# A change to a kernel

A Trainium2 kernel in raw Bass. Each change is traced through the code before it is run; then its result is given, and at the end why.

## The inputs

From the reference program:

~~~python
D_MODEL = 2048
BATCH = 1
SEQ = 512
DEPTH = 1
PLE_DIM = 256
D_CONV = D_MODEL // 2
CONV_K = 3
D_REC = D_MODEL // 2
HG_HEAD_DIM = 128
HG_HEADS = D_REC // HG_HEAD_DIM
HG_VDIM = D_REC // HG_HEADS
CHUNK = 64
EPS = 1e-6
LB_FLOOR = 1e-30
IN_SPLITS = [D_CONV, D_CONV, D_CONV, D_CONV,
             D_REC, D_REC, D_REC, D_REC,
             D_MODEL, D_MODEL]
IN_COLS = sum(IN_SPLITS)
ATTN_WIDTH = D_MODEL // 2
HEAD_DIM_ATTN = 128
N_HEADS_ATTN = ATTN_WIDTH // HEAD_DIM_ATTN
DILATION_PATTERNS = ((128, 1), (512, 4), (2048, 16))
RET_WIDTH = D_MODEL // 2
N_HEADS_RET = 4
RET_V_DIM = RET_WIDTH // N_HEADS_RET
RET_QK_DIM = RET_V_DIM // 2
RET_CHUNK = 128
MIX_WIDTH = ATTN_WIDTH + RET_WIDTH
IN_SPLIT_SIZES = (ATTN_WIDTH, ATTN_WIDTH, ATTN_WIDTH, ATTN_WIDTH,
                  N_HEADS_RET * RET_QK_DIM, N_HEADS_RET * RET_QK_DIM, RET_WIDTH, RET_WIDTH)
IN_PROJ_WIDTH = sum(IN_SPLIT_SIZES)
NORM_EPS = 1e-6
MASK_VALUE = -1e30
_drawn_inputs = setup_inputs
def setup_inputs(seed=0):
    out = dict(first_inputs(seed))
    for name, value in second_inputs(seed + 1).items():
        if name != "x":
            out[name + "_2"] = value
    return out
def setup_inputs(seed=0):
    import zlib
    import numpy as np
    out = dict(_drawn_inputs(seed))
    spreads = {}
    factors = {'norm_mix_g': 3.964,
     'hg_norm_g': 8.0,
     'ple_norm_g': 8.0,
     'final_norm_g': 2.703,
     'norm_gain_2': 8.0,
     'b_ada_2': 3.572,
     'final_gain_2': 2.844}
    for name, (base, spread) in spreads.items():
        noise = np.random.default_rng([zlib.crc32(name.encode()), seed]).standard_normal(out[name].shape)
        drawn = base * np.exp(spread * noise) if base else spread * noise
        out[name] = __import__('jax').numpy.asarray(drawn.astype(out[name].dtype))
    for name, factor in factors.items():
        out[name] = (out[name] * factor).astype(out[name].dtype)
    return out
~~~

## The kernel

This version passes the check below. Parts that the changes do not touch are left out, as marked.

~~~python
from collections import deque
import numpy as np
import concourse.bass as bass
from concourse import mybir
F32 = mybir.dt.float32
F32R = mybir.dt.float32r
F16 = mybir.dt.float16
U16 = mybir.dt.uint16
ALU = mybir.AluOpType
ACT = mybir.ActivationFunctionType
S = 512
D = 2048
EPS = 1e-6
LB_FLOOR = 1e-30
LN_SCALE = 1e15
TOEP = 896
LNEXP = "natural_log_exp_and_others"
SIG = "sigmoid_and_others"
NRAW, NSPL = 4, 3
AHEAD = 2
NDENSE = 6
SCALE = 128.0 ** -0.5
VEC = {}
# ... lines 24 to 28 left out
NVEC = _at
class Signal:
    def __init__(self, nc, name, by=1):
        self.sem, self.by, self.n, self.at = nc.alloc_semaphore(name), by, 0, {}
    def step(self, *events):
        self.n += self.by
        for e in events:
            assert e not in self.at, e
            self.at[e] = self.n
        return self.by
class Engine:
    def __init__(self, e):
        self.e, self.met, self.table = e, {}, None
    def wait_ge(self, signal, value):
        if self.met.get(signal, 0) < value:
            self.e.wait_ge(signal.sem, value)
            self.met[signal] = value
    def use(self, table):
        if table != self.table:
            self.e.preload_act_table_set(table)
            self.table = table
# ... lines 50 to 66 left out
def to_pause(part):
    answer = None
    while True:
        try:
            q = part.send(answer)
        except StopIteration:
            return False
        if q is None:
            return True
        answer = yield q
def idle(n):
    for _ in range(n):
        yield
class Turns:
    def __init__(self):
        self.chores, self.specials, self.pace, self.owed = deque(), deque(), 1.0, 0.0
    def piece(self, queue):
        while queue:
            if (yield from to_pause(queue[0])):
                return
            queue.popleft()
    def after_step(self):
        yield from self.piece(self.chores)
        self.owed += self.pace
        while self.owed >= 1:
            self.owed -= 1
            yield from self.piece(self.specials)
    def finish(self, queue):
        while queue:
            yield from self.piece(queue)
class Feed:
    def __init__(self, part):
        self.part, self.n = part, 0
    def upto(self, n):
        while self.n < n:
            self.n += 1
            yield from to_pause(self.part)
GROUPS = []
# ... lines 105 to 107 left out
    def add(name, w, row0, nk, col0):
        GROUPS.append((name, w, row0, nk, col0))
# ... lines 110 to 135 left out
NK = {name: nk for name, _, _, nk, _ in GROUPS}
FIRST = {}
UNITS = []
# ... lines 139 to 143 left out
KORDER = list(range(8, 16)) + list(range(8))
def hi_upto(n, k):
    return min(n + AHEAD if n or k else 0, len(UNITS) - 1) + 1
def lo_upto(n, k):
    return min(hi_upto(n, k), n + AHEAD + k % 2 if n else 3)
def load_upto(n, k):
    return min(lo_upto(n, k) + NRAW, len(UNITS))
def feed_upto(k, nk, ahead):
    return min((k if k < 2 else k - k % 2 + 1) + 1 + ahead, nk)
def build(nc, xT, pT, vec, logits, cst, masks, ident, w_in, w_a, w_b, w_o, w_gate, w_proj,
          w_ada, w_in2, w_out2, out):
    weights = {"w_in": w_in, "w_a": w_a, "w_b": w_b, "w_o": w_o, "w_gate": w_gate, "w_proj": w_proj,
               "w_in2": w_in2, "w_out2": w_out2}
    T, A, V, G, Y = (Engine(e) for e in (nc.tensor, nc.scalar, nc.vector, nc.gpsimd, nc.sync))
    base = 16512
    def sb(name, shape, dt, at):
        return nc.alloc_sbuf_tensor_at(name, [128] + shape, dt, offset=base + at)
    RAW = sb("RAW", [NRAW, 2, 512], F32, 0)
    WH = sb("WH", [NSPL, 2, 512], F32R, 16384)
    WL = sb("WL", [NSPL, 2, 512], F32R, 28672)
    XH = sb("XH", [16, 512], F32R, 40960)
    XL = sb("XL", [16, 512], F32R, 73728)
    C0 = 106496
    ONES = sb("ONES", [128], F32, C0)
    IDN = sb("IDN", [128], F32, C0 + 512)
    MASK = sb("MASK", [8, 128], U16, C0 + 1024)
    VV = sb("V", [NVEC], F32, C0 + 3072)
    MOD = sb("MOD", [48], F32, C0 + 3072 + 4 * NVEC)
    SM = sb("SM", [96], F32, C0 + 3264 + 4 * NVEC)
    LOGI = sb("LOGI", [8], F32, C0 + 3648 + 4 * NVEC)
    W0 = C0 + 3680 + 4 * NVEC
    def vcol(name, j):
        a, w = VEC[name]
        assert j < w
        return VV[:, a + j:a + j + 1]
    def vall(name):
        a, w = VEC[name]
        return VV[:, a:a + w]
    bank = [nc.alloc_psum_tensor(f"bank{i}", [128, 512], F32) for i in range(8)]
    dense = Signal(nc, "dense_matmuls")
    side = Signal(nc, "side_matmuls")
    hi = Signal(nc, "weights_hi")
    lo = Signal(nc, "weights_lo")
    xhi = Signal(nc, "operand_hi")
    xlo = Signal(nc, "operand_lo")
    ev_a = Signal(nc, "bank_read_by_act")
    ev_d = Signal(nc, "bank_read_by_dve")
    act = Signal(nc, "act_work")
    dve = Signal(nc, "dve_work")
    pool = Signal(nc, "pool_work")
    raw = [Signal(nc, f"raw{i}", 16) for i in range(NRAW)]
    ld = {name: Signal(nc, f"load_{name}", 16) for name in
          ("vec", "log", "idn", "msk", "x0", "x1", "x3", "x6", "x10", "xt0", "xt1", "xt2", "xt3", "p", "cst",
           "ada0", "ada1", "ada2", "x3_0", "x3_1", "x3_2", "x3_3")}
    stored = Signal(nc, "out_stored", 16)
    spilled = Signal(nc, "x3_spilled", 16)
    age = list(range(8))
    held = {b: None for b in range(8)}
    banks = {}
    shared = [False]
    def take(n, low, high):
        got = [b for b in age if shared[0] or low <= b < high][:n]
        for b in got:
            age.remove(b)
            age.append(b)
        return got
    def special_bank(key, by, event):
        b = take(1, NDENSE, 8)[0]
        banks[key] = b
        was, held[b] = held[b], (by, event)
        return bank[b], was
    def free_by(name):
        return ev_a if name[0] in ("iv", "cg", "ga", "gb", "proj", "gate", "qr", "kr", "vr", "qa", "ka", "va") else ev_d
    pe_turns, act_turns, dve_turns, sp_turns = Turns(), Turns(), Turns(), Turns()
    def pe_dense(name, xh, xl, ready, swap=False, kmap=None, fed=False, halves=False):
# ... lines 219 to 224 left out
        for k in range(nk):
# ... lines 226 to 231 left out
            for q, i in work:
                kk = kmap[q] if kmap else q
                b = mine[i]
                c = slice(i * 128, i * 128 + 128)
                if swap:
                    pairs = [(xh[:, kk, c], WH[:, s, q % 2]), (xl[:, kk, c], WH[:, s, q % 2]),
                             (xh[:, kk, c], WL[:, s, q % 2])]
                else:
                    pairs = [(WH[:, s, q % 2, c], xh[:, kk]), (WH[:, s, q % 2, c], xl[:, kk]),
                             (WL[:, s, q % 2, c], xh[:, kk])]
                for j, (l, r) in enumerate(pairs):
                    if j == 0:
                        T.wait_ge(hi, (yield hi, n))
                        T.wait_ge(xhi, (yield xhi, (ready, kk)))
                        T.wait_ge(xlo, (yield xlo, (ready, kk)))
                        if q == 0 and gone[i]:
                            T.wait_ge(gone[i][0], (yield gone[i]))
                    if j == 2:
                        T.wait_ge(lo, (yield lo, n))
                    first, final = q == 0 and j == 0, q == nk - 1 and j == 2
                    if halves:
                        nc.tensor.matmul(bank[b][:, 0:256], l, r[:, 0:256], start=first, stop=final,
                                         skip_group_check=True)
                        ins = nc.tensor.matmul(bank[b][:, 256:512], l, r[:, 256:512], start=False, stop=final,
                                               skip_group_check=True)
                    else:
                        ins = nc.tensor.matmul(bank[b][:, :], l, r, start=first, stop=final)
                    done = [(name, i)] * (j == 2 and q == nk - 1)
                    done += [("unit", n)] * (j == 2 and k % 2 == 1 and (q, i) == work[-1])
                    if done:
                        ins.then_inc(dense.sem, dense.step(*done))
            yield from pe_turns.after_step()
    made = {"hi": 0, "lo": 0, "load": 0}
    def act_dense(name, feed=None, ahead=2):
        for k in range(NK[name]):
            n = FIRST[name] + k // 2
            while made["hi"] < hi_upto(n, k):
                m = made["hi"]
                made["hi"] += 1
                A.wait_ge(raw[m % NRAW], (yield raw[m % NRAW], m))
                if m >= NSPL:
                    A.wait_ge(dense, (yield dense, ("unit", m - NSPL)))
                nc.scalar.copy(WH[:, m % NSPL], RAW[:, m % NRAW]).then_inc(hi.sem, hi.step(m))
            if feed:
                yield from feed.upto(feed_upto(k, NK[name], ahead))
            yield from act_turns.after_step()
    def dve_dense(name, feed=None, ahead=2):
        for k in range(NK[name]):
            n = FIRST[name] + k // 2
            while made["lo"] < lo_upto(n, k):
                m = made["lo"]
                made["lo"] += 1
                V.wait_ge(hi, (yield hi, m))
                if m >= NSPL:
                    V.wait_ge(dense, (yield dense, ("unit", m - NSPL)))
                nc.vector.tensor_tensor(WL[:, m % NSPL], RAW[:, m % NRAW], WH[:, m % NSPL].bitcast(F32),
                                        ALU.subtract).then_inc(lo.sem, lo.step(m))
            if feed:
                yield from feed.upto(feed_upto(k, NK[name], ahead))
            yield from dve_turns.after_step()
    def load_unit():
        m = made["load"]
        made["load"] += 1
        w, row, col = UNITS[m]
        if m >= NRAW:
            Y.wait_ge(lo, (yield lo, m - NRAW))
        nc.sync.dma_start(RAW[:, m % NRAW], weights[w][row:row + 256, col:col + 512]
                          .rearrange("(k p) n -> p k n", p=128)
                          ).then_inc(raw[m % NRAW].sem, raw[m % NRAW].step(m))
    def sp_dense(name):
        for k in range(NK[name]):
            n = FIRST[name] + k // 2
            while made["load"] < load_upto(n, k):
                yield from load_unit()
            yield from sp_turns.after_step()
    def ones_sum(out, src, event=None, start=True, stop=True):
        ins = nc.tensor.matmul(out[:, :], ONES[:, :], src, start=start, stop=stop)
        if event:
            ins.then_inc(side.sem, side.step(event))
    def rsqrt_act(key, m, y):
        A.wait_ge(dve, (yield dve, (key, "m")))
        A.use(LNEXP)
        nc.scalar.activation(y, m, ACT.Ln).then_inc(act.sem, act.step((key, "ln")))
        A.wait_ge(act, (yield act, (key, "ln")))
        nc.scalar.activation(y, y, ACT.Exp, scale=-0.5).then_inc(act.sem, act.step((key, "y")))
    def rsqrt_dve(key, scale, m, y, t, eps=EPS):
        V.wait_ge(side, (yield side, (key, "sum")))
        nc.vector.tensor_scalar(m, bank[banks[key]][:, :], scale, eps, ALU.mult, ALU.add
                                ).then_inc(dve.sem, dve.step((key, "m")))
        V.wait_ge(act, (yield act, (key, "y")))
        nc.vector.tensor_tensor(t, y, y, ALU.mult).then_inc(dve.sem, dve.step((key, "t0")))
        V.wait_ge(dve, (yield dve, (key, "t0")))
        nc.vector.scalar_tensor_tensor(out=t, in0=t, scalar=-0.5, in1=m, op0=ALU.mult, op1=ALU.mult
                                       ).then_inc(dve.sem, dve.step((key, "t")))
        V.wait_ge(dve, (yield dve, (key, "t")))
        nc.vector.scalar_tensor_tensor(out=y, in0=t, scalar=1.5, in1=y, op0=ALU.add, op1=ALU.mult
                                       ).then_inc(dve.sem, dve.step((key, "r")))
    X0 = sb("X0", [16, 512], F32, W0)
    XH1 = sb("XH1", [16, 512], F32R, W0 + 32768)
    XL1 = sb("XL1", [16, 512], F32R, W0 + 65536)
    R0 = sb("R0", [512], F32, W0 + 98304)
    SC = sb("SC", [5, 512], F32, 73728 + 11 * 2048)
    xv = xT.rearrange("(k p) s -> p k s", p=128)
    XLOADS = ([0], [1, 2], [3, 4, 5], [6, 7, 8, 9], [10, 11, 12, 13, 14, 15])
    xload = {k: ld[f"x{ks[0]}"] for ks in XLOADS for k in ks}
    LBV, T8, A8, L1P, OML = (SM[:, 8 * i:8 * i + 8] for i in range(5))
    NA8 = SM[:, 40:48]
    LF = sb("LF", [4, 512], F32, W0)
    KK = sb("KK", [4, 512], F32, W0 + 8192)
    Q = sb("Q", [4, 512], F32, W0 + 16384)
    VN = sb("VN", [4, 512], F32, W0 + 24576)
    O = sb("O", [8, 512], F32, W0 + 32768)
    YA = sb("YA", [8, 512], F32, W0 + 49152)
    CGB = sb("CGB", [4, 514], F32, W0 + 65536)
    RR = sb("RR", [512], F32, W0 + 73760)
    EE = sb("EE", [2, 512], F32, W0 + 75808)
    XX = sb("XX", [2, 512], F32, W0 + 79904)
    AT = sb("AT", [2560], F32, W0 + 84000)
    TMP = sb("TMP", [2, 512], F32, W0 + 92192)
    ATD = AT[:, :].rearrange("p (c x) -> p c x", x=640)[:, :, 0:128]
    CH = [slice(128 * c, 128 * c + 128) for c in range(4)]
    def feed_raw_act():
        A.wait_ge(ld["vec"], (yield ld["vec"], 0))
        for k in range(16):
            A.wait_ge(xload[k], (yield xload[k], 0))
            nc.scalar.activation(XH1[:, k], X0[:, k], ACT.Copy, scale=vcol("mix_g", k)
                                 ).then_inc(xhi.sem, xhi.step(("raw", k)))
            if k == 0:
                nc.scalar.activation(SC[:, 2], X0[:, k], ACT.Square).then_inc(act.sem, act.step(("sq0", k)))
            else:
                if k > 2:
                    A.wait_ge(pool, (yield pool, ("acc0", k - 2)))
                nc.scalar.activation(SC[:, k % 2], X0[:, k], ACT.Square).then_inc(act.sem, act.step(("sq0", k)))
            yield
    def feed_raw_dve():
        V.wait_ge(ld["vec"], (yield ld["vec"], 0))
        for k in range(16):
            V.wait_ge(xhi, (yield xhi, ("raw", k)))
            nc.vector.scalar_tensor_tensor(
                out=XL1[:, k], in0=X0[:, k], scalar=vcol("mix_g", k), in1=XH1[:, k].bitcast(F32),
                op0=ALU.mult, op1=ALU.subtract).then_inc(xlo.sem, xlo.step(("raw", k)))
            yield
    def feed_h_act():
        for k in range(16):
            A.wait_ge(dve, (yield dve, ("nrm", k)))
            nc.scalar.activation(XH[:, k], X0[:, k], ACT.Copy, scale=vcol("mix_g", k)
                                 ).then_inc(xhi.sem, xhi.step(("h", k)))
            yield
    def feed_h_dve():
        for k in range(17):
            if k < 16:
                V.wait_ge(dve, (yield dve, ("r0", "r")))
                V.wait_ge(xhi, (yield xhi, ("raw", k)))
                V.wait_ge(xlo, (yield xlo, ("raw", k)))
                nc.vector.tensor_tensor(X0[:, k], X0[:, k], R0[:, :], ALU.mult
                                        ).then_inc(dve.sem, dve.step(("nrm", k)))
# ... lines 388 to 396 left out
    def start_part(eng, bound, norm):
        for n in range(7):
            if eng in raw_feed:
                yield from raw_feed[eng].upto(min(16, 2 * n + 4))
            yield
        if bound:
            yield from bound
        yield
        yield
        yield from norm
        yield
        for n in range(1, 7):
            if eng in h_feed:
                yield from h_feed[eng].upto(n)
            yield
    def norm0_pe():
        b, was = special_bank("r0", dve, ("r0", "m"))
        T.wait_ge(pool, (yield pool, ("acc0", 15)))
        T.wait_ge(dve, (yield dve, "ones"))
        ones_sum(b, SC[:, 2], ("r0", "sum"))
    def bound_act():
        A.wait_ge(dve, (yield dve, "lb0"))
        A.use(LNEXP)
        nc.scalar.activation(T8, T8, ACT.Exp).then_inc(act.sem, act.step("lb_exp"))
        A.wait_ge(dve, (yield dve, "lb_oml"))
        nc.scalar.activation(L1P, OML, ACT.Ln).then_inc(act.sem, act.step("lb_l1p"))
        A.wait_ge(dve, (yield dve, "lb_scaled"))
        nc.scalar.activation(A8, T8, ACT.Ln).then_inc(act.sem, act.step("lb_ln"))
    def bound_dve():
        V.wait_ge(ld["vec"], (yield ld["vec"], 0))
        nc.vector.tensor_tensor(T8, vall("lb"), vall("lb"), ALU.subtract).then_inc(dve.sem, dve.step("lb0"))
        V.wait_ge(act, (yield act, "lb_exp"))
        nc.vector.reciprocal(A8, T8).then_inc(dve.sem, dve.step("lb1"))
        V.wait_ge(dve, (yield dve, "lb1"))
        nc.vector.tensor_tensor(T8, T8, A8, ALU.mult).then_inc(dve.sem, dve.step("lb2"))
        V.wait_ge(dve, (yield dve, "lb2"))
        nc.vector.tensor_tensor(LBV, T8, T8, ALU.subtract).then_inc(dve.sem, dve.step("lb3"))
        V.wait_ge(dve, (yield dve, "lb3"))
        nc.vector.tensor_scalar(LBV, LBV, 0.0, 1.0 - 1e-6, ALU.max, ALU.min).then_inc(dve.sem, dve.step("lb4"))
# ... lines 436 to 444 left out
    FT = [CGB[:, i, 2:514] for i in range(4)]
    FU = [EE[:, 0], EE[:, 1], XX[:, 0], XX[:, 1]]
    def forget_act(half):
# ... lines 448 to 462 left out
        else:
            A.wait_ge(pool, (yield pool, "pad"))
        for i in range(4):
            nc.scalar.activation(FT[i], LF[:, i], ACT.Abs).then_inc(act.sem, act.step(("f_abs", half, i)))
# ... lines 467 to 502 left out
    def forget_dve(half):
# ... lines 504 to 510 left out
        for i in range(4):
            V.wait_ge(dense, (yield dense, (("fl", half), i)))
            src = bank[banks["fl", half][i]][:, :]
            if half:
                nc.vector.tensor_copy(LF[:, i], src).then_inc(ev_d.sem, ev_d.step((("fl", half), i)))
            else:
                nc.vector.tensor_tensor(LF[:, i], src, R0[:, :], ALU.mult
# ... lines 518 to 527 left out
        for i in range(4):
            V.wait_ge(act, (yield act, ("f_ln", half, i)))
            nc.vector.scalar_tensor_tensor(out=FT[i], in0=LF[:, i], scalar=0.0, in1=FT[i], op0=ALU.min,
                                           op1=ALU.subtract).then_inc(dve.sem, dve.step(("f_ls", half, i)))
        V.wait_ge(act, (yield act, "lb_l1p"))
        for i in range(4):
# ... lines 534 to 542 left out
    def late(t, lev):
        h = 1 << (lev - 1)
        return t.rearrange("p (n x) -> p n x", x=2 * h)[:, :, h:]
# ... lines 546 to 598 left out
    def hgrn_act(i, hh):
# ... lines 600 to 615 left out
        for lev in range(1, 10):
            h = 1 << (lev - 1)
            E = EE[:, lev % 2]
            def vw(t):
                return t.rearrange("p (n x) -> p n x", x=2 * h)
# ... lines 621 to 653 left out
    def hgrn_dve(i, hh):
# ... lines 655 to 674 left out
        for lev in range(1, 10):
            h, u = 1 << (lev - 1), lev % 2
            E, X = EE[:, u], XX[:, u]
            n = S // (2 * h)
            def vw(t):
                return t.rearrange("p (n x) -> p n x", x=2 * h)
# ... lines 681 to 715 left out
    YH = sb("YH", [8, 512], F32R, W0)
    YL = sb("YL", [8, 512], F32R, W0 + 16384)
    M = sb("M", [16, 512], F32, W0 + 49152)
    SG = sb("SG", [4, 512], F32, W0 + 81920)
    AST = sb("AST", [3, 512], F32, W0 + 90112)
    ACC = sb("ACC", [2, 512], F32, W0 + 96256)
    CA = SM[:, 48:64]
# ... lines 723 to 739 left out
    def silu_act(name, tmp):
        for i in range(4):
            A.wait_ge(dense, (yield dense, (name, i)))
            if i > 1:
                A.wait_ge(dve, (yield dve, ("silu", name, i - 2)))
            elif name in tmp:
                A.wait_ge(dve, (yield dve, ("silu", tmp[name], i + 2)))
            A.use(SIG)
            nc.scalar.activation(TMP[:, i % 2], bank[banks[name][i]][:, :], ACT.Sigmoid
                                 ).then_inc(act.sem, act.step(("silu", name, i)))
    def silu_dve(name, dst, ready):
        for i in range(4):
            V.wait_ge(act, (yield act, ("silu", name, i)))
            nc.vector.tensor_tensor(TMP[:, i % 2], TMP[:, i % 2], bank[banks[name][i]][:, :], ALU.mult
                                    ).then_inc(ev_d.sem, ev_d.step((name, i)))
            V.wait_ge(ev_d, (yield ev_d, (name, i)))
            V.wait_ge(ready[i][0], (yield ready[i]))
            nc.vector.tensor_tensor(dst[i], dst[i], TMP[:, i % 2], ALU.mult
                                    ).then_inc(dve.sem, dve.step(("silu", name, i)))
    SILU_BEFORE = {("za", 1): ("za", 0), ("og", 0): ("za", 1), ("og", 1): ("og", 0)}
    def split_act(tag, dst, src, made_by, gone=None):
        for k in range(len(made_by)):
            A.wait_ge(made_by[k][0], (yield made_by[k]))
            if gone:
                A.wait_ge(gone[0], (yield gone))
            nc.scalar.copy(dst[:, k], src[:, k]).then_inc(xhi.sem, xhi.step((tag, k)))
            yield
    def split_dve(tag, dst, src, high, n):
        for k in range(n):
            V.wait_ge(xhi, (yield xhi, (tag, k)))
            nc.vector.tensor_tensor(dst[:, k], src[:, k], high[:, k].bitcast(F32), ALU.subtract
                                    ).then_inc(xlo.sem, xlo.step((tag, k)))
            yield
    YA_MADE = [(dve, ("silu", ("za", j // 4), j % 4)) for j in range(8)]
    O_MADE = [(dve, ("silu", ("og", j // 4), j % 4)) for j in range(8)]
    M_MADE = [(dve, ("m", j)) for j in range(16)]
    def ada_sp():
        for n in range(3):
            if n == 0:
                Y.wait_ge(xlo, (yield xlo, ("ya", 7)))
                Y.wait_ge(dve, (yield dve, ("silu", ("og", 1), 3)))
            load_ada(n)
        yield
        for n in range(192):
            if n + 3 < 192:
                Y.wait_ge(dve, (yield dve, ("ada", n)))
                load_ada(n + 3)
            yield
    def load_ada(n):
        c, k = divmod(n, 16)
        s = ld[f"ada{n % 3}"]
        nc.sync.dma_start(AST[:, n % 3], w_ada[k * 128:k * 128 + 128, 512 * c:512 * c + 512]
                          ).then_inc(s.sem, s.step(n))
    def ada_act():
        A.wait_ge(ld["vec"], (yield ld["vec"], 0))
        A.use(SIG)
        nc.scalar.activation(CA, vall("c"), ACT.Sigmoid).then_inc(act.sem, act.step("ca"))
        yield
        yield from idle(192)
# ... lines 799 to 839 left out
    XT = sb("XT", [16, 512], F32, W0 + 49152)
    X1 = sb("X1", [16, 512], F32, W0)
    PH = sb("PH", [2, 512], F32R, W0 + 32768)
    PL = sb("PL", [2, 512], F32R, W0 + 36864)
    PR = sb("PR", [2, 512], F32, W0 + 40960)
    AC = sb("AC", [2, 512], F32, W0 + 45056)
    GT = sb("GT", [4, 512], F32, W0 + 81920)
    NN = sb("NN", [4, 512], F32, W0 + 90112)
    SQ2 = sb("SQ2", [6, 512], F32, W0 + 32768)
    WG = sb("WG", [5, 128], F32, W0 + 49152)
    R1, R12 = NN[:, 1], NN[:, 3]
    GG = SM[:, 64:80]
    GF = SM[:, 48:64]
    x3_dram = nc.dram_tensor("x3_dram", [128, 16, 512], F32, kind="Internal").ap()
    def load_xt(i):
        Y.wait_ge(xlo, (yield xlo, ("m", 4 * i + 3)))
        nc.sync.dma_start(XT[:, 4 * i:4 * i + 4], xv[:, 4 * i:4 * i + 4]
                          ).then_inc(ld[f"xt{i}"].sem, ld[f"xt{i}"].step(0))
    def feed_g_act():
        for k in range(16):
            A.wait_ge(dve, (yield dve, ("gn", k)))
            A.wait_ge(dense, (yield dense, (("wo", 3), 3)))
            nc.scalar.activation(XH[:, k], GT[:, k % 4], ACT.Copy, scale=vcol("ple_g", k)
                                 ).then_inc(xhi.sem, xhi.step(("g", k)))
            yield
# ... lines 865 to 882 left out
    def feed_h2_act():
        A.wait_ge(dve, (yield dve, ("mod", 11)))
        for k in range(16):
            A.wait_ge(dve, (yield dve, ("h2n", k)))
            A.wait_ge(dense, (yield dense, (("gate", 3), 3)))
            nc.scalar.activation(XH[:, k], GT[:, k % 4], ACT.Identity, bias=MOD[:, k:k + 1]
                                 ).then_inc(xhi.sem, xhi.step(("h2", k)))
            yield
# ... lines 891 to 913 left out
    def rows_of(feed, n):
        for i in range(1, n + 1):
            yield from feed.upto(i)
            yield
    def spill_dve():
        V.wait_ge(dve, (yield dve, ("r_1", "r")))
        V.wait_ge(pool, (yield pool, ("acc2", 11)))
        for k in range(16):
            V.wait_ge(dve, (yield dve, ("h2n", min(k + 1, 15))))
            nc.vector.scalar_tensor_tensor(out=X1[:, k], in0=X1[:, k], scalar=vcol("fin_g", k), in1=R1,
                                           op0=ALU.mult, op1=ALU.mult).then_inc(dve.sem, dve.step(("x3", k)))
            yield
    def spill_sp():
        for k in range(16):
            if k % 4 == 3:
                Y.wait_ge(dve, (yield dve, ("x3", k)))
                nc.sync.dma_start(x3_dram[:, k - 3:k + 1], X1[:, k - 3:k + 1]
                                  ).then_inc(spilled.sem, spilled.step(k))
            yield
    YY = sb("Y", [16, 512], F32, W0 + 32768)
    V2 = sb("V2", [4, 1024], F32, W0)
    KB = sb("KB", [4, 512], F32, W0)
    VB = sb("VB", [4, 512], F32, W0 + 8192)
    KA0 = sb("KA0", [4, 512], F32, W0 + 16384)
    VA0 = sb("VA0", [4, 512], F32, W0 + 24576)
    PT = sb("PT", [4, 512], F32, W0 + 65536)
    PP = sb("PP", [2, 512], F32, W0 + 73728)
    TB = sb("TB", [TOEP], F32, W0 + 77824)
    TN = sb("TN", [4, 512], F32, W0 + 81408)
    CT = sb("CT", [2, TOEP], F16, W0 + 89600)
    CM = sb("CM", [3, TOEP], F16, W0 + 93184)
    LG = SM[:, 80:88]
    L8 = SM[:, 88:96]
    SS = sb("SS", [8], F32, W0 + 98560)
    TP = TN[:, 0:2].rearrange("p a b -> p (a b)")[:, 0:TOEP]
# ... lines 949 to 1036 left out
        def scores(i):
            b, was = special_bank(("as", h, i), dve, ("amax", h, i))
            T.wait_ge(was[0], (yield was))
            T.wait_ge(ev_a, (yield ev_a, (("qa", half), j)))
            T.wait_ge(ev_a, (yield ev_a, (("ka", half), j)))
            nc.tensor.matmul(b[:, :], YY[:, h, 128 * i:128 * i + 128], K[:, j], start=True, stop=True
                             ).then_inc(side.sem, side.step(("as", h, i)))
# ... lines 1044 to 1073 left out
        def soft(i):
            st = SS[:, 4 * (i % 2):4 * (i % 2) + 4]
            A.wait_ge(dve, (yield dve, ("aneg", h, i)))
            A.use(LNEXP)
            nc.scalar.activation(PP[:, i % 2], PP[:, i % 2], ACT.Exp, bias=st[:, 1:2]
                                 ).then_inc(act.sem, act.step(("aexp", h, i)))
# ... lines 1080 to 1104 left out
    def attention_dve(h, left):
        sl = -float(2.0 ** -(h + 1))
        def soft(i):
# ... lines 1108 to 1118 left out
            nc.vector.tensor_scalar(st[:, 1:2], st[:, 0:1], -1.0, None, ALU.mult
                                    ).then_inc(dve.sem, dve.step(("aneg", h, i)))
        V.wait_ge(ld["cst"], (yield ld["cst"], 0))
        if h == 0:
            V.wait_ge(dve, (yield dve, ("rp", 3, 3)))
# ... lines 1124 to 1150 left out
    TZ = sb("TZ", [4, 512], F32, W0 + 81408)
# ... lines 1152 to 1156 left out
    ZNEXT = {8: 12, 12: 0, 0: 4}
    ZBASE = (8, 12, 0, 4)
    def y_made(k):
        return (dve, ("y", k)) if k >= 8 else (act, ("ay", k))
    def z_rest_dve(zb):
        for i in range(4):
            V.wait_ge(act, (yield act, ("zsig", zb + i)))
            V.wait_ge(ev_d, (yield ev_d, (("z", zb), i)))
            nc.vector.tensor_tensor(YY[:, zb + i], YY[:, zb + i], TZ[:, i], ALU.mult
                                    ).then_inc(dve.sem, dve.step(("gated", zb + i)))
            yield
    def feed_y_act():
        for k in KORDER:
            A.wait_ge(dve, (yield dve, ("gated", k)))
            A.wait_ge(dense, (yield dense, ("unit", FIRST["z", 4] + k // 2)))
            nc.scalar.copy(XH[:, k], YY[:, k]).then_inc(xhi.sem, xhi.step(("y", k)))
            yield
    def feed_y_dve():
        for k in KORDER:
            V.wait_ge(xhi, (yield xhi, ("y", k)))
            nc.vector.tensor_tensor(XL[:, k], YY[:, k], XH[:, k].bitcast(F32), ALU.subtract
                                    ).then_inc(xlo.sem, xlo.step(("y", k)))
            yield
    y_feed = {"act": Feed(feed_y_act()), "dve": Feed(feed_y_dve())}
    def pe():
# ... lines 1182 to 1217 left out
        for g in range(4):
            yield from pe_dense(("proj", g), PH, PL, "p")
            if g == 0:
                b, was = special_bank("r_ple", dve, ("r_ple", "m"))
                T.wait_ge(was[0], (yield was))
                T.wait_ge(pool, (yield pool, ("acc1", 11)))
                ones_sum(b, AC[:, 0], None, stop=False)
                for i in range(4):
# ... lines 1226 to 1232 left out
        T.wait_ge(was2[0], (yield was2))
        T.wait_ge(pool, (yield pool, ("acc2", 11)))
        T.wait_ge(dve, (yield dve, "wg"))
        ones_sum(b2, AC[:, 1], None, stop=False)
# ... lines 1237 to 1271 left out
        for g in range(4):
            yield from pe_dense(("out", g), XH, XL, "y", kmap=KORDER, fed=True)
        b, was = special_bank("r_out", dve, ("r_out", "m"))
        T.wait_ge(was[0], (yield was))
        T.wait_ge(pool, (yield pool, ("acc3", 11)))
        ones_sum(b, A2[:, :], None, stop=False)
        for i in range(4):
            T.wait_ge(act, (yield act, ("sq3", 12 + i)))
            ones_sum(b, G2[:, i], ("r_out", "sum") if i == 3 else None, start=False, stop=i == 3)
    def act_program():
        turns = act_turns
        A.use(LNEXP)
        for name, dst, src in (("vec", VV[:, :], vec), ("log", LOGI[:, :], logits.partition_broadcast(128)),
                               ("idn", IDN[:, :], ident),
                               ("msk", MASK[:, :, :], masks.rearrange("p (l t) -> p l t", l=8))):
            nc.scalar.dma_start(dst, src).then_inc(ld[name].sem, ld[name].step(0))
        turns.specials.append(start_part("act", bound_act(), rsqrt_act("r0", SC[:, 3], R0[:, :])))
        yield from act_dense(("fl", 0), raw_feed["act"])
        yield from turns.finish(turns.specials)
        for half in range(2):
            if half:
                yield from act_dense(("fl", 1))
                yield from turns.finish(turns.specials)
            work = forget_act(half)
            yield from to_pause(work)
            turns.chores.append(work)
            yield from act_dense(("q", half), None if half else h_feed["act"])
            yield from turns.finish(turns.chores)
# ... lines 1300 to 1364 left out
        for g in range(4):
            yield from act_dense(("wo", g), None if g else m_feed)
            if g == 0:
                A.wait_ge(ld["p"], (yield ld["p"], 0))
                A.wait_ge(xlo, (yield xlo, ("o", 7)))
                A.wait_ge(dense, (yield dense, (("wb", 3), 3)))
                for k in range(2):
                    nc.scalar.copy(PH[:, k], PR[:, k]).then_inc(xhi.sem, xhi.step(("p", k)))
            for i in range(4):
                j = 4 * g + i
# ... lines 1375 to 1378 left out
                else:
                    dst = GT[:, i]
                    if j > 4:
                        A.wait_ge(pool, (yield pool, ("acc1", j - 4)))
                    else:
                        A.wait_ge(dve, (yield dve, ("m", 15)))
                nc.scalar.activation(dst, X1[:, j], ACT.Square).then_inc(act.sem, act.step(("sq1", j)))
        for g in range(4):
            yield from act_dense(("proj", g))
# ... lines 1388 to 1396 left out
        for g in range(4):
            yield from act_dense(("gate", g), g_feed["act"])
            for i in range(4):
                A.wait_ge(dense, (yield dense, (("gate", g), i)))
                if g:
                    A.wait_ge(dve, (yield dve, ("x2", 4 * g - 4 + i)))
                else:
                    A.wait_ge(xlo, (yield xlo, ("g", 12 + i)))
# ... lines 1405 to 1407 left out
            for i in range(4):
                j = 4 * g + i
                A.wait_ge(dve, (yield dve, ("x2", j)))
                if g == 3:
                    A.wait_ge(dense, (yield dense, (("proj", 3), 3)))
# ... lines 1413 to 1415 left out
                for u in range(2):
# ... lines 1417 to 1420 left out
                    else:
                        A.wait_ge(dense, (yield dense, (("proj", 3), 3)))
                        if j > 1:
                            A.wait_ge(pool, (yield pool, ("acc2u", u, j - 1)))
                        dst = SQ2[:, u]
                    nc.scalar.activation(dst, X1[:, j], ACT.Square, scale=scale
# ... lines 1427 to 1439 left out
        for i in range(4):
            A.wait_ge(dense, (yield dense, (("kr", 0), i)))
            nc.scalar.activation(YY[:, 9 + 2 * i], bank[banks["kr", 0][i]][:, :], ACT.Copy, scale=SCALE
                                 ).then_inc(ev_a.sem, ev_a.step((("kr", 0), i)))
        A.wait_ge(ld["log"], (yield ld["log"], 0))
        nc.scalar.activation(L8, LOGI[:, :], ACT.Abs).then_inc(act.sem, act.step("lg0"))
        A.wait_ge(act, (yield act, "lg0"))
        A.use(LNEXP)
# ... lines 1448 to 1515 left out
                                         ).then_inc(act.sem, act.step(("x4", j)))
        yield from rsqrt_act("r_out", N2[:, 0], N2[:, 1])
    def first_norm_act():
        yield from idle(4)
        yield from rsqrt_act("r_1", NN[:, 0], R1)
    def first_norm_dve():
        yield from idle(4)
        V.wait_ge(dve, (yield dve, ("r_12", "r")))
        yield from rsqrt_dve("r_1", 1.0 / D, NN[:, 0], R1, NN[:, 2])
    def dve_program():
# ... lines 1526 to 1606 left out
        for g in range(4):
# ... lines 1608 to 1613 left out
            for i in range(4):
                j = 4 * g + i
                V.wait_ge(dense, (yield dense, (("wo", g), i)))
                V.wait_ge(ld[f"xt{g}"], (yield ld[f"xt{g}"], 0))
                nc.vector.tensor_tensor(X1[:, j], XT[:, j], bank[banks["wo", g][i]][:, :], ALU.add
                                        ).then_inc(ev_d.sem, ev_d.step((("wo", g), i)))
# ... lines 1620 to 1624 left out
        for g in range(4):
            yield from dve_dense(("gate", g), g_feed["dve"])
            for i in range(4):
# ... lines 1628 to 1634 left out
                nc.vector.tensor_tensor(X1[:, j], X1[:, j], GT[:, i], ALU.add
                                        ).then_inc(dve.sem, dve.step(("x2", j)))
            if g == 2:
                nc.vector.tensor_scalar(WG[:, 4], ONES[:, :], EPS, None, ALU.mult
# ... lines 1639 to 1693 left out
        for g in range(4):
            yield from dve_dense(("out", g), y_feed["dve"])
            for i in range(4):
                j = 4 * g + i
                V.wait_ge(dense, (yield dense, (("out", g), i)))
                V.wait_ge(ld[f"x3_{g}"], (yield ld[f"x3_{g}"], 0))
                nc.vector.scalar_tensor_tensor(
                    out=X3[:, j], in0=bank[banks["out", g][i]][:, :], scalar=MOD[:, 32 + j:33 + j], in1=X3[:, j],
# ... lines 1702 to 1704 left out
        for k in range(16):
            if k < 12 and k % 3 != 2:
                V.wait_ge(act, (yield act, ("x4", k)))
                nc.vector.tensor_tensor(X3[:, k], X3[:, k], N2[:, 1], ALU.mult
                                        ).then_inc(dve.sem, dve.step(("out", k)))
# ... lines 1710 to 1714 left out
    def pool_program():
        for k in range(1, 16):
            G.wait_ge(act, (yield act, ("sq0", k)))
            if k > 1:
                G.wait_ge(pool, (yield pool, ("acc0", k - 1)))
            nc.gpsimd.tensor_tensor(SC[:, 2], SC[:, 2], SC[:, k % 2], ALU.add
                                    ).then_inc(pool.sem, pool.step(("acc0", k)))
        G.wait_ge(dense, (yield dense, (("fl", 0), 3)))
        nc.gpsimd.memset(AT[:, 0:2048], 0.0).then_inc(pool.sem, pool.step("at0"))
        nc.gpsimd.memset(CGB[:, :, 0:2], 0.0).then_inc(pool.sem, pool.step("pad"))
        for hh in range(8):
            if hh:
                G.wait_ge(act, (yield act, ("low", hh - 1, 9)))
            nc.gpsimd.memset(RR[:, :], 0.0).then_inc(pool.sem, pool.step(("r", hh)))
        for j in range(1, 12):
            G.wait_ge(act, (yield act, ("sq1", j)))
            if j > 1:
                G.wait_ge(pool, (yield pool, ("acc1", j - 1)))
            nc.gpsimd.tensor_tensor(AC[:, 0], AC[:, 0], GT[:, j % 4], ALU.add
                                    ).then_inc(pool.sem, pool.step(("acc1", j)))
        for j in range(1, 12):
            for u in range(2):
                G.wait_ge(act, (yield act, ("sq2u", u, j)))
                if j > 1:
                    G.wait_ge(pool, (yield pool, ("acc2u", u, j - 1)))
                nc.gpsimd.tensor_tensor(AC[:, u], AC[:, u], SQ2[:, u], ALU.add
                                        ).then_inc(pool.sem, pool.step(("acc2u", u, j),
                                                                       *([("acc2", j)] if u else [])))
        G.wait_ge(spilled, (yield spilled, 15))
        G.wait_ge(xlo, (yield xlo, ("h2", 15)))
        nc.gpsimd.dma_start(CT[:, :, :], cst[:, 0:2 * TOEP].rearrange("p (a b) -> p a b", a=2)
                            ).then_inc(ld["cst"].sem, ld["cst"].step("first"))
        nc.gpsimd.dma_start(CM[:, :, :], cst[:, 2 * TOEP:].rearrange("p (a b) -> p a b", a=3)
                            ).then_inc(ld["cst"].sem, ld["cst"].step(0))
        for j in range(1, 12):
            G.wait_ge(act, (yield act, ("sq3", j)))
            if j > 1:
                G.wait_ge(pool, (yield pool, ("acc3", j - 1)))
            nc.gpsimd.tensor_tensor(A2[:, :], A2[:, :], G2[:, j % 4], ALU.add
                                    ).then_inc(pool.sem, pool.step(("acc3", j)))
        G.wait_ge(dve, (yield dve, ("r_out", "r")))
        for k in range(2, 12, 3):
            G.wait_ge(act, (yield act, ("x4", k)))
            nc.gpsimd.tensor_tensor(X3[:, k], X3[:, k], N2[:, 1], ALU.mult
                                    ).then_inc(pool.sem, pool.step(("out", k)))
    def sp():
        turns = sp_turns
        def load_x(ks):
            s = ld[f"x{ks[0]}"]
            nc.sync.dma_start(X0[:, ks[0]:ks[-1] + 1], xv[:, ks[0]:ks[-1] + 1]).then_inc(s.sem, s.step(0))
        load_x(XLOADS[0])
        for n in range(NRAW):
            yield from load_unit()
            load_x(XLOADS[1 + n])
        for half in range(2):
            for name in ("fl", "q", "iv", "cg", "xa", "bg", "za"):
                yield from sp_dense((name, half))
        yield from sp_dense(("og", 0))
        yield from sp_dense(("og", 1))
        turns.specials.append(idle(8))
        for g in range(4):
            yield from sp_dense(("ga", g))
            if g == 0:
                turns.specials.append(ada_sp())
                turns.pace = 1.2
            yield from sp_dense(("wa", g))
        for g in range(4):
# ... lines 1782 to 1789 left out
        def load_rest():
            yield from idle(5)
            yield from load_xt(2)
            yield from idle(4)
            yield from load_xt(3)
# ... lines 1795 to 1798 left out
        nc.sync.dma_start(PR[:, :, :], pT.rearrange("(k p) s -> p k s", p=128)
                          ).then_inc(ld["p"].sem, ld["p"].step(0))
        for g in range(1, 4):
            yield from sp_dense(("wo", g))
# ... lines 1803 to 1815 left out
        for i in range(4):
            nc.sync.dma_start(X3[:, 4 * i:4 * i + 4], x3_dram[:, 4 * i:4 * i + 4]
                              ).then_inc(ld[f"x3_{i}"].sem, ld[f"x3_{i}"].step(0))
        for g in range(4):
            yield from sp_dense(("out", g))
# ... lines 1821 to 1830 left out
def constants():
    d = np.arange(TOEP)[None, :] - 384 - np.arange(128)[:, None]
    n = abs(d)
    count = (n <= 64).astype(int) + ((n <= 256) & (n % 4 == 0)) + ((n <= 1024) & (n % 16 == 0))
    cst = np.concatenate([np.maximum(d, 0), np.maximum(-d, 0), d >= 0, d <= 0, count], 1).astype(np.float16)
    s, t = np.arange(128)[:, None], np.arange(128)[None, :]
    masks = [s == t]
    for lev in range(1, 8):
        h = 1 << (lev - 1)
        masks.append((s // (2 * h) == t // (2 * h)) & (s % (2 * h) < h) & (t % (2 * h) >= h))
    return cst, np.concatenate(masks, 1).astype(np.uint16), np.eye(128, dtype=np.float32)
def kernel(**inputs):
# ... lines 1843 to 1845 left out
    def cols(v):
        return np.ascontiguousarray(v.reshape(-1, 128).T)
    vec = np.concatenate([cols(i[n]) for n in (
        "norm_mix_g", "conv_w", "lb_param", "hg_norm_g", "ple_norm_g", "final_norm_g", "c_2",
        "norm_gain_2", "b_ada_2", "final_gain_2")], 1)
    logits = np.concatenate([i["ret_decay_logit_f_2"].reshape(1, 4), i["ret_decay_logit_b_2"].reshape(1, 4)], 1)
    cst, masks, ident = constants()
# ... lines 1853 to 1861 left out
    args = {k[3:]: nc.dram_tensor(k, v.shape, mybir.dt.from_np(v.dtype), kind="ExternalInput").ap()
            for k, v in arrays.items()}
    out = nc.dram_tensor("out", (D, S), F32, kind="ExternalOutput").ap()
# ... lines 1865 to 1868 left out
~~~

## The check

Each version is built for the chip and then run in the instruction-level simulator with its race detector on. The run must end, and the outputs must be finite and agree with the reference within bounds. A version can fail by a data race, a semaphore race, a deadlock, NaN or inf, wrong values, a read of memory that it has not written, or a refusal by the build. The simulator fills memory that was never written with NaN and refuses most reads of bytes that still belong to an earlier tile.

## Change 1, to the kernel above

~~~diff
--- before.py
+++ after.py
@@ -193,7 +193,7 @@
     pool = Signal(nc, "pool_work")
     raw = [Signal(nc, f"raw{i}", 16) for i in range(NRAW)]
     ld = {name: Signal(nc, f"load_{name}", 16) for name in
-          ("vec", "log", "idn", "msk", "x0", "x1", "x3", "x6", "x10", "xt0", "xt1", "xt2", "xt3", "p", "cst",
+          ("vec", "log", "idn", "msk", "x0", "x1", "x2", "x4", "x7", "x11", "w0", "xt0", "xt1", "xt2", "xt3", "p", "cst",
            "ada0", "ada1", "ada2", "x3_0", "x3_1", "x3_2", "x3_3")}
     stored = Signal(nc, "out_stored", 16)
     spilled = Signal(nc, "x3_spilled", 16)
@@ -241,13 +241,13 @@
                              (WL[:, s, q % 2, c], xh[:, kk])]
                 for j, (l, r) in enumerate(pairs):
                     if j == 0:
-                        T.wait_ge(hi, (yield hi, n))
+                        T.wait_ge(hi, (yield hi, n if n or q else "first"))
                         T.wait_ge(xhi, (yield xhi, (ready, kk)))
                         T.wait_ge(xlo, (yield xlo, (ready, kk)))
                         if q == 0 and gone[i]:
                             T.wait_ge(gone[i][0], (yield gone[i]))
                     if j == 2:
-                        T.wait_ge(lo, (yield lo, n))
+                        T.wait_ge(lo, (yield lo, n if n or q else "first"))
                     first, final = q == 0 and j == 0, q == nk - 1 and j == 2
                     if halves:
                         nc.tensor.matmul(bank[b][:, 0:256], l, r[:, 0:256], start=first, stop=final,
@@ -268,6 +268,13 @@
             while made["hi"] < hi_upto(n, k):
                 m = made["hi"]
                 made["hi"] += 1
+                if m == 0:
+                    yield from feed.upto(1)
+                    A.wait_ge(ld["w0"], (yield ld["w0"], 0))
+                    nc.scalar.copy(WH[:, 0, 0], RAW[:, 0, 0]).then_inc(hi.sem, hi.step("first"))
+                    A.wait_ge(raw[0], (yield raw[0], 0))
+                    nc.scalar.copy(WH[:, 0, 1], RAW[:, 0, 1]).then_inc(hi.sem, hi.step(0))
+                    continue
                 A.wait_ge(raw[m % NRAW], (yield raw[m % NRAW], m))
                 if m >= NSPL:
                     A.wait_ge(dense, (yield dense, ("unit", m - NSPL)))
@@ -281,6 +288,13 @@
             while made["lo"] < lo_upto(n, k):
                 m = made["lo"]
                 made["lo"] += 1
+                if m == 0:
+                    yield from feed.upto(1)
+                    for k2, event in ((0, "first"), (1, 0)):
+                        V.wait_ge(hi, (yield hi, event))
+                        nc.vector.tensor_tensor(WL[:, 0, k2], RAW[:, 0, k2], WH[:, 0, k2].bitcast(F32), ALU.subtract
+                                                ).then_inc(lo.sem, lo.step(event))
+                    continue
                 V.wait_ge(hi, (yield hi, m))
                 if m >= NSPL:
                     V.wait_ge(dense, (yield dense, ("unit", m - NSPL)))
@@ -332,7 +346,7 @@
     R0 = sb("R0", [512], F32, W0 + 98304)
     SC = sb("SC", [5, 512], F32, 73728 + 11 * 2048)
     xv = xT.rearrange("(k p) s -> p k s", p=128)
-    XLOADS = ([0], [1, 2], [3, 4, 5], [6, 7, 8, 9], [10, 11, 12, 13, 14, 15])
+    XLOADS = ([0], [1], [2, 3], [4, 5, 6], [7, 8, 9, 10], [11, 12, 13, 14, 15])
     xload = {k: ld[f"x{ks[0]}"] for ks in XLOADS for k in ks}
     LBV, T8, A8, L1P, OML = (SM[:, 8 * i:8 * i + 8] for i in range(5))
     NA8 = SM[:, 40:48]
@@ -356,12 +370,19 @@
             A.wait_ge(xload[k], (yield xload[k], 0))
             nc.scalar.activation(XH1[:, k], X0[:, k], ACT.Copy, scale=vcol("mix_g", k)
                                  ).then_inc(xhi.sem, xhi.step(("raw", k)))
-            if k == 0:
-                nc.scalar.activation(SC[:, 2], X0[:, k], ACT.Square).then_inc(act.sem, act.step(("sq0", k)))
-            else:
-                if k > 2:
-                    A.wait_ge(pool, (yield pool, ("acc0", k - 2)))
-                nc.scalar.activation(SC[:, k % 2], X0[:, k], ACT.Square).then_inc(act.sem, act.step(("sq0", k)))
+            for j in range(k - 1 if k else 16, 16 if k == 15 else k):
+                if j > 2:
+                    A.wait_ge(pool, (yield pool, ("acc0", j - 2)))
+                nc.scalar.activation(SC[:, j % 2 if j else 2], X0[:, j], ACT.Square
+                                     ).then_inc(act.sem, act.step(("sq0", j)))
+            if k == 8:
+                nc.scalar.dma_start(MASK[:, :, :], masks.rearrange("p (l t) -> p l t", l=8)
+                                    ).then_inc(ld["msk"].sem, ld["msk"].step(0))
+            if k == 9:
+                nc.scalar.dma_start(IDN[:, :], ident).then_inc(ld["idn"].sem, ld["idn"].step(0))
+            if k == 10:
+                nc.scalar.dma_start(LOGI[:, :], logits.partition_broadcast(128)
+                                    ).then_inc(ld["log"].sem, ld["log"].step(0))
             yield
     def feed_raw_dve():
         V.wait_ge(ld["vec"], (yield ld["vec"], 0))
@@ -1281,10 +1302,7 @@
     def act_program():
         turns = act_turns
         A.use(LNEXP)
-        for name, dst, src in (("vec", VV[:, :], vec), ("log", LOGI[:, :], logits.partition_broadcast(128)),
-                               ("idn", IDN[:, :], ident),
-                               ("msk", MASK[:, :, :], masks.rearrange("p (l t) -> p l t", l=8))):
-            nc.scalar.dma_start(dst, src).then_inc(ld[name].sem, ld[name].step(0))
+        nc.scalar.dma_start(VV[:, :], vec).then_inc(ld["vec"].sem, ld["vec"].step(0))
         turns.specials.append(start_part("act", bound_act(), rsqrt_act("r0", SC[:, 3], R0[:, :])))
         yield from act_dense(("fl", 0), raw_feed["act"])
         yield from turns.finish(turns.specials)
@@ -1762,10 +1780,19 @@
         def load_x(ks):
             s = ld[f"x{ks[0]}"]
             nc.sync.dma_start(X0[:, ks[0]:ks[-1] + 1], xv[:, ks[0]:ks[-1] + 1]).then_inc(s.sem, s.step(0))
+        def load_half(k, signal):
+            w, row, col = UNITS[0]
+            nc.sync.dma_start(RAW[:, 0, k], weights[w][row + 128 * k:row + 128 * k + 128, col:col + 512]
+                              ).then_inc(signal.sem, signal.step(0))
         load_x(XLOADS[0])
-        for n in range(NRAW):
+        load_half(0, ld["w0"])
+        load_x(XLOADS[1])
+        load_half(1, raw[0])
+        made["load"] = 1
+        for n in range(1, NRAW):
             yield from load_unit()
             load_x(XLOADS[1 + n])
+        load_x(XLOADS[5])
         for half in range(2):
             for name in ("fl", "q", "iv", "cg", "xa", "bg", "za"):
                 yield from sp_dense((name, half))
~~~

### Trace

1. Hunks in order.
- `ld` names: x3, x6, x10 go; x2, x4, x7, x11, w0 come.
- `pe_dense`: the `hi` and `lo` waits use `"first"` when n = 0 and q = 0.
- `act_dense`: unit 0 becomes two copies, into WH[:, 0, 0] and WH[:, 0, 1], after `feed.upto(1)`.
- `dve_dense`: unit 0 becomes two subtractions, into WL[:, 0, 0] and WL[:, 0, 1].
- `XLOADS`: six groups instead of five.
- `feed_raw_act`: each Square but the last comes one trip later; the MASK, IDN and LOGI loads are issued at k = 8, 9, 10.
- `act_program`: only the vec load stays at the start.
- `sp`: unit 0 of RAW comes in two DMAs, with the X0 loads regrouped.

2. Names. The groups start at 0, 1, 2, 4, 7, 11, and `ld` now holds x0, x1, x2, x4, x7, x11. Coverage is 0; 1; 2-3; 4-6; 7-10; 11-15, so all 16 keys of `xload` exist. No printed line uses the removed names; x3_0 to x3_3 remain. The net growth is two semaphores, to 41 allocated in the printed lines, against the 256 on the core, of which some are reserved.

3. SP order: `load_x([0])`, half 0 on w0, `load_x([1])`, half 1 on raw[0], then units 1, 2, 3, each followed by XLOADS[2], [3], [4], then XLOADS[5]. Every group is loaded once. `made["load"] = 1` makes the next `load_unit` take m = 1 into RAW slot 1. Half k reads rows row + 128k onward, which is what `"(k p) n -> p k n"` gave. Both sides are [128, 512].

4. Semaphore values of the loads. w0 reaches 16; raw[0] reaches 16 for half 1 and 32 for unit 4. Can the two DMAs on raw[0] mix? The DMA page warns that two DMAs in flight on one semaphore fill each other's count. Unit 4 is issued after `Y.wait_ge(lo, (yield lo, m - NRAW))` with m - NRAW = 0. `lo.step(0)` is the second DVE subtraction, which waited on hi event 0, and that copy waited on raw[0] at 16. Half 1 has therefore landed in full before unit 4 is issued.

5. Unit 0 on ScalarE. `hi_upto(0, 0)` is 1, so m = 0 alone. `feed.upto(1)` emits XH1[:, 0] after vec and x0. Then the w0 wait, the copy of half 0 (hi = 1), the raw[0] wait, and the copy of half 1 (hi = 2). `continue` skips the general copy, so event 0 is stepped once. At k = 1, `hi_upto(0, 1)` is 3, so m = 1, 2 give hi = 3, 4. Consumers look values up in `at`, so the shift by one reaches them all. No dense wait is needed because slot 0 is fresh. Unit 3 reuses it behind `dense` event ("unit", 0).

6. Unit 0 on VectorE. `lo_upto(0, 0)` is min(1, 3) = 1. XL1[:, 0] waits on xhi ("raw", 0), which ScalarE issues before either half copy, so no cycle forms. Then half 0 waits on hi 1 and gives lo = 1; half 1 waits on hi 2 and gives lo = 2. Is RAW landed for VectorE? hi 1 follows w0 and hi 2 follows raw[0], so yes. The call for ("fl", 0) in `dve_program` is left out, so its feed argument is not visible; nothing is guessed from that.

7. TensorE waits. The expression parses as a pair (hi, n or "first"). For n = 0, q = 0 it waits for hi 1 and lo 1 and reads WH[:, 0, 0] and WL[:, 0, 0]. For q = 1, `n or q` is true, the event is 0, the values are 2 and 2, and the reads are index 1. For n = 1 it waits for hi 3. `met` skips a wait only when an equal or larger value was already met, so q = 1 still waits for 2 after q = 0 met 1. Writing half 1 while half 0 is read touches disjoint bytes. The `work` lines are left out; the operand index q % 2 and the choice of event use the same q.

8. Unit 0's slot freeing. Unit 4 overwrites RAW[:, 0], which ScalarE and VectorE both read. lo 2 follows both subtractions in the strict FIFO of VectorE, and those followed both ScalarE copies through hi. All four reads are closed by that one wait.

9. Squares by hand. k = 0: `range(16, 0)` is empty. k = 1: j = 0 into SC[:, 2]. k = 2: j = 1 into SC[:, 1]. k = 3: j = 2 into SC[:, 0]. k = 4: j = 3 waits for acc0 1 before rewriting SC[:, 1]. k = 9: j = 8 waits for acc0 6. k = 15: `range(14, 16)` gives j = 14 (acc0 12) and j = 15 (acc0 13). All 16 are made once, in order.

10. Could the delay make a cycle with GpSimd? acc0 13 needs sq0 13, issued at k = 14, before k = 15. acc0 1 needs sq0 1 at k = 2, before k = 4. GpSimd's first add reads SC[:, 2] after sq0 1, whose `act` value is above sq0 0's. No cycle and no stale read.

11. X0 is scaled in place by `feed_h_dve`. Is the late Square of X0[:, 15] done by then? That write waits on ("r0", "r"), which follows the sum, which follows `T.wait_ge(pool, (yield pool, ("acc0", 15)))`, which follows sq0 15. Closed. `upto(16)` in `start_part` reaches the pause at the end of k = 15, after both squares were emitted, and before `rsqrt_act`, so ScalarE does not block ahead of its own squares.

12. Moved DMAs. They have no waits of their own and sit behind X0 waits that SP's loads satisfy: x7 and the rest come before SP's wait for lo 0. The printed LOGI reader has `A.wait_ge(ld["log"], ...)` first. The MASK and IDN readers lie in the left-out hgrn and attention parts; their event lookup works by name at whatever point the load is emitted. The destinations lie between C0 and W0, clear of XL, which ends at 106496. VV is still loaded first, and both raw feeds wait on vec.

13. Legality. The copies are SBUF to SBUF [128, 512] with F32R outputs, as XH1 is written; the subtraction's inputs all start at partition 0, so the quadrant warning on the VectorE page does not apply. The table set is chosen by `A.use(LNEXP)` before the first Copy, and the ScalarE page lists copy among the functions in every set.

14. Weighing. No fault was found. The riskiest new access is TensorE's read of half 0 at hi 1 and lo 1 while half 1 is still being made; the q-dependent event closes it for q = 1. The reload of RAW slot 0 is closed by the wait on `lo` event 0. The remaining doubt is in the left-out `dve_program` call and the hgrn and attention waits. The forecast is that the version should pass.

Verdict before the run: it passes the check (chance of passing: 92 in 100).

### Result

The version passed the check. It also gave the right result on a Trainium2 chip.

## Why change 1 passed

A near version failed with a semaphore race:

~~~text
SemaphoreRace: Activation (I-131) waits for semaphore $111 raw0 >= 16, which can be met by SP (I-118) (incremented it to 16) and also by SP (I-120) (incremented it to 32): on hardware the wait may pass after either.
~~~

From that version to this one:

~~~diff
--- before.py
+++ after.py
@@ -194,5 +194,5 @@
     raw = [Signal(nc, f"raw{i}", 16) for i in range(NRAW)]
     ld = {name: Signal(nc, f"load_{name}", 16) for name in
-          ("vec", "log", "idn", "msk", "x0", "x1", "x2", "x4", "x7", "x11", "xt0", "xt1", "xt2", "xt3", "p", "cst",
+          ("vec", "log", "idn", "msk", "x0", "x1", "x2", "x4", "x7", "x11", "w0", "xt0", "xt1", "xt2", "xt3", "p", "cst",
            "ada0", "ada1", "ada2", "x3_0", "x3_1", "x3_2", "x3_3")}
     stored = Signal(nc, "out_stored", 16)
@@ -271,5 +271,5 @@
                 if m == 0:
                     yield from feed.upto(1)
-                    A.wait_ge(raw[0], (yield raw[0], "first"))
+                    A.wait_ge(ld["w0"], (yield ld["w0"], 0))
                     nc.scalar.copy(WH[:, 0, 0], RAW[:, 0, 0]).then_inc(hi.sem, hi.step("first"))
                     A.wait_ge(raw[0], (yield raw[0], 0))
@@ -1781,12 +1781,12 @@
             s = ld[f"x{ks[0]}"]
             nc.sync.dma_start(X0[:, ks[0]:ks[-1] + 1], xv[:, ks[0]:ks[-1] + 1]).then_inc(s.sem, s.step(0))
-        def load_half(k, event):
+        def load_half(k, signal):
             w, row, col = UNITS[0]
             nc.sync.dma_start(RAW[:, 0, k], weights[w][row + 128 * k:row + 128 * k + 128, col:col + 512]
-                              ).then_inc(raw[0].sem, raw[0].step(event))
+                              ).then_inc(signal.sem, signal.step(0))
         load_x(XLOADS[0])
-        load_half(0, "first")
+        load_half(0, ld["w0"])
         load_x(XLOADS[1])
-        load_half(1, 0)
+        load_half(1, raw[0])
         made["load"] = 1
         for n in range(1, NRAW):
~~~

The weak place is the start of unit 0, where its two halves travel as separate DMAs in flight together. Nothing makes SP wait between `load_half(0, ld["w0"])` and `load_half(1, raw[0])`; only the load of X0 group 1 is issued between them. ScalarE must copy RAW[:, 0, 0] only when half 0 has landed. The line that keeps this right is `A.wait_ge(ld["w0"], (yield ld["w0"], 0))`: w0 is raised by one DMA only, so 16 has one meaning.

In the near version both halves stepped raw[0], to 16 and 32, and ScalarE waited for 16. The message names that wait, `raw0 >= 16`, met by SP I-118 or SP I-120. These are likely the two half loads. The DMA page gives the chip's reason: each DMA's increments come from up to 16 engines that finish independently, so 16 on a shared semaphore can be a mixture and half 0 may be incomplete.

In this version raw[0] reaches 16 by half 1 alone. Its next increment, unit 4, is issued only after `Y.wait_ge(lo, (yield lo, m - NRAW))` with m = 4, that is lo = 2. That value follows the ScalarE wait on raw[0]. The rule rests on the DMA page and the message.

The trace in hindsight. The forecast was right. Step 4 decided it: w0 and raw[0] each reach 16 by one DMA, and unit 4 comes behind lo event 0. It treated raw[0] against unit 4 in full but did not spell out why half 0 needs its own semaphore, and step 14 ranked a TensorE read as riskier. The recount gives 41 semaphores, hi 1 to 4 for the first copies, and the same acc0 waits. Step 6 left the `dve_program` call open and step 12 the hgrn and attention waits for MASK and IDN; the pass settles both for the simulator, and the chip run gave the right result.

To carry over. When one load is split into two DMAs whose halves are awaited separately, check, for each half's wait, that every other DMA that raises its semaphore is counted by the wait, or is ordered after the wait or after the increments that it counts.
